# A change to a kernel

A Trainium2 kernel in raw Bass. Each change is traced through the code before it is run; then its result is given, and at the end why.

## The inputs

From the reference program:

~~~python
D_MODEL = 1024
BATCH = 1
SEQ = 2048
DEPTH = 1
CTX_LEN = 256
GRID_W = 64
RMS_EPS = 1e-6
ROPE_BASE = 10000.0
GDN_HEADS = 4
GDN_DK = 128
GDN_DV = 128
GDN_QK_W = GDN_HEADS * GDN_DK
GDN_V_W = GDN_HEADS * GDN_DV
CONV_W = 5
CHUNK = 64
N_DIR = 2
FNET_GROUPS = 4
FNET_GROUP_CH = 64
FNET_W = FNET_GROUPS * FNET_GROUP_CH
NA_HEADS = 4
NA_DH = 64
NA_W = NA_HEADS * NA_DH
WIN_R = 8
WIN_C = 16
N_BRANCH = 3
N_EXPERTS = 16
EC_CAPACITY_FACTOR = 2
D_EXPERT = 1024
IN_SPLITS = (GDN_QK_W, GDN_QK_W, GDN_V_W, GDN_V_W, N_DIR * GDN_HEADS, N_DIR * GDN_HEADS,
             FNET_W, NA_W, NA_W, NA_W, N_BRANCH * D_MODEL)
N_IN = sum(IN_SPLITS)
kernel_name = 'hybrid_gdn_fnet_natten_ec_moe_dit'
_drawn_inputs = setup_inputs
def setup_inputs(seed: int = 0) -> dict:
    key = jax.random.key(seed)
    ks = jax.random.split(key, 26)
    f32 = jnp.float32
    L, D = DEPTH, D_MODEL
    nrm = lambda k, shape, s: jax.random.normal(k, shape, f32) * s
    dt = jnp.exp(jax.random.uniform(ks[11], (L, N_DIR, GDN_HEADS), f32, math.log(1e-3), math.log(1e-1)))
    return {
        'x': nrm(ks[0], (BATCH, SEQ, D), 1.0),
        'c': nrm(ks[1], (BATCH, D), 1.0),
        'ctx': nrm(ks[2], (BATCH, CTX_LEN, D), 1.0),
        'c_ctx': nrm(ks[3], (D,), 1.0),
        'w_mod': nrm(ks[4], (L, D, 6 * D), 0.5 * D ** -0.5),
        'b_mod': nrm(ks[5], (L, 6 * D), 0.01),
        'norm1_w': 1.0 + nrm(ks[6], (L, D), 0.1),
        'norm2_w': 1.0 + nrm(ks[7], (L, D), 0.1),
        'w_in': nrm(ks[8], (L, D, N_IN), D ** -0.5),
        'conv_w': nrm(ks[9], (L, CONV_W, 2 * GDN_QK_W + GDN_V_W), CONV_W ** -0.5),
        'a_log': jnp.log(jax.random.uniform(ks[10], (L, N_DIR, GDN_HEADS), f32, 1.0, 16.0)),
        'dt_bias': dt + jnp.log(-jnp.expm1(-dt)),
        'gdn_norm_w': 1.0 + nrm(ks[12], (L, GDN_DV), 0.1),
        'na_qn_w': 1.0 + nrm(ks[13], (L, NA_DH), 0.1),
        'na_kn_w': 1.0 + nrm(ks[14], (L, NA_DH), 0.1),
        'na_rpb': nrm(ks[15], (L, NA_HEADS, 2 * WIN_R - 1, 2 * WIN_C - 1), 0.1),
        'w_br_a': nrm(ks[16], (L, GDN_V_W, D), GDN_V_W ** -0.5),
        'w_br_b': nrm(ks[17], (L, FNET_W, D), FNET_W ** -0.5),
        'w_br_c': nrm(ks[18], (L, NA_W, D), NA_W ** -0.5),
        'w_out': nrm(ks[19], (L, D, D), D ** -0.5),
        'w_router': nrm(ks[20], (L, D, N_EXPERTS), D ** -0.5),
        'w_e_gate': nrm(ks[21], (L, N_EXPERTS, D, D_EXPERT), D ** -0.5),
        'w_e_up': nrm(ks[22], (L, N_EXPERTS, D, D_EXPERT), D ** -0.5),
        'w_e_down': nrm(ks[23], (L, N_EXPERTS, D_EXPERT, D), D_EXPERT ** -0.5),
    }
def setup_inputs(seed=0):
    import zlib
    import numpy as np
    out = dict(_drawn_inputs(seed))
    spreads = {}
    factors = {'ctx': 4.319,
     'b_mod': 6.684,
     'norm2_w': 3.073,
     'a_log': 4.632,
     'gdn_norm_w': 5.456,
     'na_qn_w': 8.0,
     'na_kn_w': 8.0,
     'na_rpb': 8.0}
    for name, (base, spread) in spreads.items():
        noise = np.random.default_rng([zlib.crc32(name.encode()), seed]).standard_normal(out[name].shape)
        drawn = base * np.exp(spread * noise) if base else spread * noise
        out[name] = __import__('jax').numpy.asarray(drawn.astype(out[name].dtype))
    for name, factor in factors.items():
        out[name] = (out[name] * factor).astype(out[name].dtype)
    return out
~~~

## The kernel

This version passes the check below. Parts that the changes do not touch are left out, as marked.

~~~python
from collections import namedtuple
from contextlib import ExitStack
import numpy as np
import concourse.bass as bass
from concourse import mybir
F32 = mybir.dt.float32
U32 = mybir.dt.uint32
F32R = mybir.dt.float32r
ACT = mybir.ActivationFunctionType
ALU = mybir.AluOpType
AX_X = mybir.AxisListType.X
P = 128
D = 1024
KD = D // P
CTX = 256
SEQ = 2048
T = CTX + SEQ
NT = T // P
CT = CTX // P
LT = SEQ // P
POS = NT + CT
EPS = 1e-6
H = 4
# ... lines 24 to 27 left out
CONVO = CONVW - 2 * PAD
GRID = 64
WR, WC = 8, 16
ROWS = SEQ // GRID
DH = 64
HP = 2
# ... lines 34 to 37 left out
BLOCKS = [(0, CTX)] + [(CTX + 512 * b, 512) for b in range(4)]
NEG = -1e30
C_ID, C_ONE, C_BLK, C_ROT = 0, P, 2 * P, 3 * P
C_DIR = 4 * P
# ... lines 42 to 45 left out
C_FLIP = C_WIN + GRID
C_W = C_FLIP + P
# ... lines 48 to 51 left out
F_W = F_K2 + 2 * P
class Steps:
    def __init__(self, eng, sem, start=0):
        self.eng, self.sem, self.start, self.n = eng, sem, start, 0
    def done(self, ins):
        self.n += 1
        return ins.then_inc(self.sem, 1)
    def settle(self):
        self.eng.wait_ge(self.sem, self.start + self.n)
def hold(eng, sem):
    eng.sem_inc(sem, 1)
def sbuf(nc, c, name, shape, dt=F32):
    return c.enter_context(nc.sbuf_tensor("sb_" + name, shape, dt))
def psum(nc, c, name, shape=(P, 512), dt=F32):
    return c.enter_context(nc.psum_tensor(name, list(shape), dt))
def sems(nc, c, prefix, names):
    made = {n: nc.alloc_semaphore(prefix + "_" + n) for n in names.split()}
    def clear():
        nc.clear_and_free_semaphores(list(made.values()))
# ... lines 71 to 215 stand in the diff
NG = len(TG)
NROT = NB - 1
# ... lines 218 to 221 left out
def windows(eng, window):
    for kind in range(3):
        window((0, kind), (0, kind - 1) if kind > 0 else None, (0, kind - 2) if kind > 1 else None)
    with eng.Fori(1, H) as h:
        for kind in range(3):
# ... lines 227 to 233 stand in the diff
        cv = sbuf(nc, c, "cv", [P, CONVO])
        sl = sbuf(nc, c, "sl", [P, 3, T])
        tt = sbuf(nc, c, "turned", [P, NT, P])
        rs = sbuf(nc, c, "rsb", [P, T])
# ... lines 238 to 256 stand in the diff
                def stores(h):
                    for kind in range(2):
                        sp.wait_ge(s.rot, NROT * (2 * h + kind + 1))
                        store(h, dst[kind], sl[:, kind].rearrange("p (n c) -> p n c", c=P), s_st[kind])
                    for kind in range(2):
                        sp.wait_ge(s.trc, NG * (2 * h + kind + 1))
# ... lines 263 to 278 stand in the diff
                    t = 3 * h + kind
                    t0, wd = BLOCKS[b]
                    if b == 0:
# ... lines 282 to 287 stand in the diff
                    last.then_inc(s.proj, 1)
                def turn_pairs(h, kind, b):
                    r = 2 * h + kind
                    t0, wd = BLOCKS[b + 1]
                    pe.wait_ge(s.nrm, r + 1)
# ... lines 293 to 300 left out
                def transpose(h, kind):
# ... lines 302 to 304 left out
                    else:
                        pe.wait_ge(s.silu, 2 * (3 * h + 3))
                    for j, (n0, cnt) in enumerate(TG):
                        wait(pe, s.trc, NG * m + max(j - 1, 0))
                        for i in range(cnt):
# ... lines 310 to 317 stand in the diff
                            turn_pairs(*two, b - 1)
                    if one and one[1] < 2:
                        sums(*one)
                    if two and two[1] > 0:
                        transpose(*two)
                windows(nc.tensor, window)
# ... lines 324 to 330 stand in the diff
                        t0, wd = BLOCKS[b]
                        if b == 0:
                            wait(act, s.cdone, t - 2)
                        act.wait_ge(s.proj, NB * t + b + 1)
                        at = t0 + PAD * (1 if b == 0 else 2)
                        nc.scalar.activation(raw[:, kind, at:at + wd], ps[:, b % BANKS, 0:wd], ACT.Copy).then_inc(s.rawp, 1)
# ... lines 337 to 355 left out
                def reciprocal_roots(h, kind):
                    r = 2 * h + kind
                    act.wait_ge(s.root, NB * (r + 1))
                    nc.scalar.activation(rs[:], rs[:], ACT.Exp, scale=-0.5).then_inc(s.rec, 1)
                def copy_turned(h, kind):
                    m = 2 * h + kind - 1
                    wait(act, s.stt, 32 * m)
                    for j, (n0, cnt) in enumerate(TG):
# ... lines 364 to 369 stand in the diff
                        activate(*one)
                    if new:
# ... lines 372 to 376 left out
                    if one and one[1] < 2:
                        reciprocal_roots(*one)
# ... lines 379 to 385 stand in the diff
                    if 0 in taps:
                        dve.wait_ge(s.rawp, NB * (t + 2))
                        wait(dve, s.silu, 2 * t)
                        if kind == 1:
                            dve.wait_ge(s.sum, NB * (2 * h + 1))
# ... lines 391 to 404 left out
                def rotate(h, kind, b):
                    t0, wd = BLOCKS[b + 1]
# ... lines 407 to 432 left out
def mixer_inputs(nc, g):
# ... lines 434 to 437 left out
    NORM = [(g.qn[:, j, 512 * b:512 * (b + 1)], 0) for j in range(HP) for b in range(NL)]
# ... lines 439 to 445 left out
        sq = sbuf(nc, c, "sqn", [P, 2, 512])
        rs = sbuf(nc, c, "rsn", [P, 2, 512])
        nw = sbuf(nc, c, "nw", [P, 2])
        ps = psum(nc, c, "z_ps", (P, 5, 512))
        pn = psum(nc, c, "zn_ps")
        pt = psum(nc, c, "zt_ps", (P, 2, 512))
        s = sems(nc, c, "mi", "w0 w1 wt blk blkc ev evc z0 z1 tok vcp acp sq sum root rec nrm st")
        s_w, s_z = [s.w0, s.w1], [s.z0, s.z1]
# ... lines 454 to 469 left out
            def _(pool):
                for n in range(NZ + len(REST)):
                    if n >= 2:
                        pool.wait_ge(s.blk, NL * (n - 1))
                    pool.dma_start(w[:, n % 2], g.w_ch[12 + n if n < NZ else REST[n - NZ][0]]).then_inc(s_w[n % 2], 16)
# ... lines 475 to 531 left out
                def root(i):
                    wd = NORM[i][0].shape[-1]
                    act.wait_ge(s.sum, i + 1)
                    if i >= 2:
                        act.wait_ge(s.nrm, i - 1)
                    nc.scalar.activation(rs[:, i % 2, 0:wd], pn[:, 0:wd], ACT.Sqrt, bias=g.eps[:, 0:1],
                                         scale=1.0 / DH).then_inc(s.root, 1)
# ... lines 539 to 569 left out
        x, y, t, acc = (sbuf(nc, c, "dec" + n, [P, NT, 8]) for n in "xyta")
        gdf = sbuf(nc, c, "gdf", [P, 2, POS, H])
        rows = sbuf(nc, c, "egrow", [POS * H, 2, P])
        ps = psum(nc, c, "dec_ps", (P, 4, POS * H))
        pt = psum(nc, c, "dect_ps")
# ... lines 575 to 577 left out
            def _(sp):
                sp.wait_ge(s.row, 1)
                sp.dma_start(g.eg_d.rearrange("d n h p -> (n h) d p"), rows[:]).then_inc(s.st, 16)
                sp.wait_ge(s.st, 16)
            @block.gpsimd
            def _(pool):
                pool.dma_start(par[:, 0], g.a_log.partition_broadcast(P)).then_inc(s.par, 16)
                pool.dma_start(par[:, 1], g.dt_bias.partition_broadcast(P)).then_inc(s.par, 16)
# ... lines 586 to 650 left out
            def _(pe):
                pe.wait_ge(s.own, 27)
                for d in range(2):
                    for j in range(2):
                        last = nc.tensor.matmul(ps[:, 2 * d + j], g.dirt(d, j), gdf[:, d].rearrange("p n h -> p (n h)"),
                                                start=True, stop=True)
                last.then_inc(s.sum, 1)
                pe.wait_ge(s.ex, 4)
                for d in range(2):
                    last = nc.tensor.transpose(pt[0:POS * H, d * P:(d + 1) * P], g.egc[:, d].rearrange("p n h -> p (n h)"), g.ident)
                last.then_inc(s.tr, 1)
def delta_rule(nc, g):
# ... lines 663 to 667 left out
    HALF = P // 2
# ... lines 669 to 676 left out
        dec, sb, dq, mt, mn, tm, qr, qk, qg, ke, kg, rb, vn, st = map(two, (
            "dec", "sb", "dq", "mt", "mn", "tm", "qr", "qk", "qg", "ke", "kgd", "rb", "vn", "st"))
        pm = [sbuf(nc, c, f"pm{d}", [P, H * HALF + WIDE - HALF]) for d in range(2)]
        after = sbuf(nc, c, "after", [P, 2, P], F32R)
# ... lines 681 to 1057 left out
def wait(eng, sem, value):
    if not isinstance(value, int) or value > 0:
        eng.wait_ge(sem, value)
def attention(nc, g):
# ... lines 1062 to 1064 left out
    KT = KEYS // P
# ... lines 1066 to 1096 left out
    with ExitStack() as c:
# ... lines 1098 to 1102 left out
        pt = sbuf(nc, c, "probs_t", [P, 2, KT, P])
# ... lines 1104 to 1111 left out
        s = sems(nc, c, "at", "v pad z rp sk bt0 qb sc cx add mx nm ex rc tp ptd pta o oe ot ote st0 st1")
        s_st = [s.st0, s.st1]
        with nc.Block() as block:
# ... lines 1115 to 1247 left out
            def _(dve):
# ... lines 1249 to 1261 left out
                def rest(i, k):
# ... lines 1263 to 1280 left out
def fourier(nc, g):
# ... lines 1282 to 1288 left out
    with ExitStack() as c:
        ft = sbuf(nc, c, "ft", [P, F_W])
        zc = sbuf(nc, c, "zc", [P, 2, 4, 512])
        zs = sbuf(nc, c, "zs", [P, 2, 2, 512])
        y = sbuf(nc, c, "yf", [P, 2, 512])
        ybt = sbuf(nc, c, "ybt", [P, 2, SEQ])
# ... lines 1295 to 1301 stand in the diff
        k2c, k2s = (ft[:, F_K2 + j * P:F_K2 + (j + 1) * P] for j in range(2))
        with nc.Block() as block:
# ... lines 1304 to 1309 stand in the diff
                sp.wait_ge(s.zst0, 16 * CH // 2)
                sp.wait_ge(s.zst1, 16 * CH // 2)
# ... lines 1312 to 1320 stand in the diff
                for n in range(N2):
                    wait(pe, s.ae, n - 1)
# ... lines 1323 to 1326 left out
                for q in range(CH):
                    wait(pe, s.m, 4 * (q - 1))
                    a, b = (ab[:, j, 2 * q:2 * q + 2].rearrange("p n c -> p (n c)") for j in range(2))
                    re, im = pz[:, q % 2, 0], pz[:, q % 2, 1]
                    nc.tensor.matmul(re, dft[0], a, start=True, stop=False)
# ... lines 1332 to 1337 stand in the diff
                        wait(pe, s.ye, q - 1)
                        for j in range(2):
# ... lines 1340 to 1342 left out
                    if q:
# ... lines 1344 to 1348 left out
                        last.then_inc(s.pq, 1)
            @block.scalar
            def _(act):
                for n in range(N2):
# ... lines 1353 to 1358 stand in the diff
                    nc.scalar.activation(y[:, q % 2], pa[:, q % 2], ACT.Copy).then_inc(s.ye, 1)
            @block.vector
            def _(dve):
                v = nc.vector
                for q in range(CH):
                    u = q % 2
                    dve.wait_ge(s.pz, q + 1)
                    wait(dve, s.zz, 2 * (q - 1))
                    tw = [t[:, 2 * q:2 * q + 2, None].broadcast_to([P, 2, FN]) for t in (twc, tws)]
# ... lines 1368 to 1373 stand in the diff
                        k1 = (2 * q + j) * LO
                        out = ybt[:].rearrange("p a (k t) -> p a k t", t=N1)[:, :, :, k1:k1 + LO]
                        v.tensor_copy(out, pq[:, q % 2, j * FN:(j + 1) * FN].rearrange("p (a k t) -> p a k t", a=2, t=LO)).then_inc(s.qe, 1)
            @block.gpsimd
            def _(pool):
                for q in range(CH):
                    u = q % 2
                    pool.wait_ge(s.m, 4 * q + 4)
                    wait(pool, (s.zst0, s.zst1)[u], 16 * (q // 2))
                    nc.gpsimd.tensor_tensor(zs[:, u, 0], zc[:, u, 0], zc[:, u, 1], ALU.subtract).then_inc(s.zz, 1)
                    nc.gpsimd.tensor_tensor(zs[:, u, 1], zc[:, u, 2], zc[:, u, 3], ALU.add).then_inc(s.zz, 1)
def merge(nc, g):
    NBK = SEQ // 512
    BT = 512 // P
    NBR = 3
# ... lines 1389 to 1391 left out
    with ExitStack() as c:
# ... lines 1393 to 1401 left out
        pr = sbuf(nc, c, "prm", [P, NBR, 512])
# ... lines 1403 to 1405 left out
        pn = [psum(nc, c, f"pnm{n}") for n in range(2)]
        s = sems(nc, c, "me", "cst ldo ldh w0 w1 w2 w3 wh wl hh hl oh ol osum sq sum root rec oa gate sig br prod add y y0 y1 held")
        s_w, s_y = [s.w0, s.w1, s.w2, s.w3], [s.y0, s.y1]
        scans = [of[:, d].rearrange("p (b h i) -> p b h i", b=BT, h=H) for d in range(2)]
        roots, squares = (of[:, d].rearrange("p (h t) -> p h t", h=H) for d in range(2))
# ... lines 1411 to 1426 left out
            def _(sp):
                sp.dma_start(gnw[:], g.gdn_norm).then_inc(s.cst, 16)
                with nc.sync.Fori(0, NBK) as b:
                    with nc.sync.Fori(0, KD) as j:
                        m = b * KD + j
                        at = nc.sync.snap(j + 0)
                        for n in range(NC):
                            sp.wait_ge(s.wl, NC * m + n + 1)
                            sp.dma_start(w[:, n], g.w_br[at] if n == WB else g.w_gates[at, :, n]).then_inc(s_w[n], 16)
# ... lines 1436 to 1513 left out
                def square(b):
                    act.wait_ge(s.osum, b + 1)
                    a(squares, ob[:, 0:H], ACT.Square).then_inc(s.sq, 1)
                def root(b, heads):
                    for h in heads:
                        act.wait_ge(s.sum, H * b + h + 1)
                        a(roots[:, h], pn[h % 2][:], ACT.Sqrt, bias=g.eps[:, 0:1], scale=1.0 / DK).then_inc(s.root, 1)
# ... lines 1521 to 1634 left out
        rows = sbuf(nc, c, "rowsm", [P, 3, D])
# ... lines 1636 to 1639 left out
        st = sbuf(nc, c, "stat", [P, 2])
        po = [[psum(nc, c, f"po{u}{n}") for n in range(2)] for u in range(2)]
        pt = [psum(nc, c, f"ptp{n}") for n in range(2)]
# ... lines 1643 to 1645 left out
        s_ld, s_x, s_st = [s.y0, s.y1], [s.x0, s.x1], [s.st0, s.st1]
# ... lines 1647 to 1662 left out
                def load_x(t, u):
                    wait(sp, s_st[u], 16 * (t - u))
                    sp.dma_start(xt[:, u], g.x[bass.ds(t * P, P)]).then_inc(s_x[u], 16)
# ... lines 1666 to 1683 left out
            def _(pool):
                with nc.gpsimd.Fori(0, LT // 2) as i:
                    for u in range(2):
                        at = nc.gpsimd.snap(i * 2 * P + u * P)
                        pool.wait_ge(s.h2, 2 * i + u + 1)
                        hold(pool, s.held)
                        pool.dma_start(g.out[bass.ds(at, P)], xt[:, u]).then_inc(s_st[u], 16)
                        pool.dma_start(g.h2_d[bass.ds(at, P)], h2[:, u]).then_inc(s_st[u], 16)
                for u in range(2):
                    pool.wait_ge(s_st[u], 16 * LT)
# ... lines 1694 to 1827 left out
        ps = psum(nc, c, "aff_ps", (P, 2, 512))
        pt = psum(nc, c, "ct_ps")
# ... lines 1830 to 1833 left out
            def _(act):
                act.wait_ge(s.own, 2)
                nc.scalar.activation(g.logits, g.logits, ACT.Exp).then_inc(s.ex, 1)
                for q in range(2):
                    act.wait_ge(s.tr, q + 1)
                    nc.scalar.activation(aff[:, q * 512:(q + 1) * 512], ps[0:2 * E, q], ACT.Copy).then_inc(s.trc, 1)
# ... lines 1840 to 1904 left out
def experts(nc, g):
    NF = FE // P
    NW = 3 * NF
    HALF = CAP // P
    RAW, CUT = NW // 2, NF
# ... lines 1910 to 1925 left out
        py = [[psum(nc, c, f"ey{a}{n}") for n in range(2)] for a in range(HALF)]
        s = sems(nc, c, "ex", "cst pick ga0 ga1 tr xh xl used wh wl sig hid hh hl yb sc0 sc1 held " + " ".join(f"w{n}" for n in range(RAW)))
        s_w = list(s[-RAW:])
# ... lines 1929 to 2120 left out
    for half in range(2):
# ... lines 2122 to 2127 left out
        before, after = (l <= m, l > m) if d == 0 else (l >= m, l < m)
        at = C_DIR + d * N_DIRT * P
# ... lines 2130 to 2139 left out
    j, col = i[:, None] % GRID, np.arange(GRID)[None, :]
# ... lines 2141 to 2149 left out
    n2 = SEQ // P
# ... lines 2151 to 2161 left out
    rope = np.stack([np.cos(ang), np.sin(ang)], axis=1).astype(np.float32)
# ... lines 2163 to 2169 left out
def layouts(i):
# ... lines 2171 to 2173 left out
    def tiles(m):
# ... lines 2175 to 2177 left out
    part = [w_in[:, a:b] for a, b in zip(cuts[:-1], cuts[1:])]
# ... lines 2179 to 2190 left out
        "w_ch": tiles(np.concatenate([q, k, v, z, qn, kn, u], axis=1)),
# ... lines 2192 to 2206 left out
def shared(tensors):
    class Shared(namedtuple("Tensors", list(tensors))):
        pass
# ... lines 2210 to 2215 stand in the diff
    "v_d": (T, 2 * P),
    "h2_d": (SEQ, D),
# ... lines 2218 to 2225 left out
def program(nc, g, stages=99):
    with ExitStack() as c:
        consts = sbuf(nc, c, "consts_sb", [P, C_W])
        eps = sbuf(nc, c, "eps_sb", [P, 1])
        g.eps = eps[:]
        g.ident, g.ones, g.blk, g.rot = (consts[:, at:at + P] for at in (C_ID, C_ONE, C_BLK, C_ROT))
        g.window = consts[:, C_WIN:C_WIN + GRID]
        g.flip = consts[:, C_FLIP:C_FLIP + P]
        g.dirt = lambda d, j: consts[:, C_DIR + (d * N_DIRT + j) * P:C_DIR + (d * N_DIRT + j + 1) * P]
        g.level = lambda d, lev: consts[:, C_LEV + (d * N_LEV + lev) * P:C_LEV + (d * N_LEV + lev + 1) * P]
# ... lines 2236 to 2250 stand in the diff
            mixer_inputs(nc, g)
            if stages >= 2.5:
# ... lines 2253 to 2262 left out
        g.top_idx = sbuf(nc, c, "top_idx", [P, CAP // P, E], U32)[:]
        merge(nc, g)
# ... lines 2265 to 2282 stand in the diff
    nc = bacc.Bacc("TRN2", target_bir_lowering=False, num_devices=1)
    arrays = {"in_" + n: a for n, a in layouts({n: np.asarray(a) for n, a in inputs.items()}).items()}
# ... lines 2285 to 2291 left out
~~~

## The check

Each version is built for the chip and then run in the instruction-level simulator with its race detector on. The run must end, and the outputs must be finite and agree with the reference within bounds. A version can fail by a data race, a semaphore race, a deadlock, NaN or inf, wrong values, a read of memory that it has not written, or a refusal by the build. The simulator fills memory that was never written with NaN and refuses most reads of bytes that still belong to an earlier tile.

## Change 1, to the kernel above

~~~diff
--- before.py
+++ after.py
@@ -71,145 +71,6 @@
         nc.all_engine_barrier()
     c.callback(clear)
     return namedtuple("Semaphores", list(made))(**made)
-def modulation(nc, g):
-    SLOTS = 6
-    with ExitStack() as c:
-        cc = sbuf(nc, c, "cc", [P, KD, 2])
-        cs = sbuf(nc, c, "cs", [P, KD, 2])
-        csb = sbuf(nc, c, "csb", [P, KD, P])
-        wcol = sbuf(nc, c, "wcol", [P, KD, 2 * D])
-        bcol = sbuf(nc, c, "bcol", [P, 2 * KD])
-        n1 = sbuf(nc, c, "n1", [P, KD])
-        wrow = sbuf(nc, c, "wrow", [P, SLOTS, 2 * D])
-        rows = sbuf(nc, c, "rows", [P, 4, D])
-        brow = sbuf(nc, c, "brow", [P, 4 * D])
-        n2 = sbuf(nc, c, "n2", [P, D])
-        ps = psum(nc, c, "mod_ps", (P, 8, 512))
-        s = sems(nc, c, "mod", "small srow wcol silu bc col row fin rowfin st used " + " ".join(f"w{n}" for n in range(SLOTS)))
-        s_w = list(s[-SLOTS:])
-        pcol = ps[:, 0, 0:4 * KD].rearrange("p (m s) -> p m s", s=2)
-        with nc.Block() as block:
-            @block.sync
-            def _(sp):
-                sp.dma_start(cc[:], g.cc).then_inc(s.small, 16)
-                sp.dma_start(bcol[:], g.b_mod_col).then_inc(s.small, 16)
-                sp.dma_start(n1[:], g.norm1).then_inc(s.small, 16)
-                sp.dma_start(wcol[:], g.w_mod_col).then_inc(s.wcol, 16)
-                for k in range(2 * KD):
-                    wait(sp, s.used, k - SLOTS + 1)
-                    sp.dma_start(wrow[:, k % SLOTS], g.w_mod_row[k]).then_inc(s_w[k % SLOTS], 16)
-                sp.wait_ge(s.rowfin, 9)
-                sp.dma_start(g.rows_d, rows[:]).then_inc(s.st, 16)
-                sp.wait_ge(s.st, 16)
-            @block.gpsimd
-            def _(pool):
-                pool.dma_start(brow[:], g.b_mod_row.partition_broadcast(P)).then_inc(s.srow, 16)
-                pool.dma_start(n2[:], g.norm2.partition_broadcast(P)).then_inc(s.srow, 16)
-            @block.scalar
-            def _(act):
-                act.wait_ge(s.small, 48)
-                nc.scalar.activation(cs[:], cc[:], ACT.Silu).then_inc(s.silu, 1)
-            @block.tensor
-            def _(pe):
-                pe.wait_ge(s.silu, 1)
-                pe.wait_ge(s.wcol, 16)
-                for m in range(2 * KD):
-                    for k in range(KD):
-                        last = nc.tensor.matmul(pcol[:, m], wcol[:, k, m * P:(m + 1) * P], cs[:, k],
-                                                start=(k == 0), stop=(k == KD - 1))
-                last.then_inc(s.col, 1)
-                pe.wait_ge(s.bc, 1)
-                pe.wait_ge(s.fin, 3)
-                for half in range(2):
-                    for k in range(KD):
-                        n = half * KD + k
-                        pe.wait_ge(s_w[n % SLOTS], 16 * (n // SLOTS + 1))
-                        for j in range(4):
-                            last = nc.tensor.matmul(ps[:, half * 4 + j], csb[:, k], wrow[:, n % SLOTS, j * 512:(j + 1) * 512],
-                                                    start=(k == 0), stop=(k == KD - 1))
-                        last.then_inc(s.used, 1)
-                    last = None
-            @block.vector
-            def _(dve):
-                own = Steps(dve, s.fin)
-                dve.wait_ge(s.silu, 1)
-                nc.vector.tensor_copy(csb[:], cs[:, :, 0:1].broadcast_to([P, KD, P])).then_inc(s.bc, 1)
-                dve.wait_ge(s.small, 48)
-                dve.wait_ge(s.srow, 32)
-                dve.wait_ge(s.col, 1)
-                own.done(nc.vector.tensor_tensor(g.mod1[:, 0], pcol[:, 0:KD], bcol[:, 0:KD, None].broadcast_to([P, KD, 2]), ALU.add))
-                own.done(nc.vector.tensor_tensor(g.mod1[:, 1], pcol[:, KD:], bcol[:, KD:, None].broadcast_to([P, KD, 2]), ALU.add))
-                own.settle()
-                own.done(nc.vector.scalar_tensor_tensor(g.mod1[:, 1], g.mod1[:, 1], 1.0, n1[:, :, None].broadcast_to([P, KD, 2]),
-                                                        ALU.add, ALU.mult))
-                own = Steps(dve, s.rowfin)
-                for half in range(2):
-                    dve.wait_ge(s.used, (half + 1) * KD)
-                    for j in range(half * 4, half * 4 + 4):
-                        own.done(nc.vector.tensor_tensor(rows[:, j // 2, (j % 2) * 512:(j % 2 + 1) * 512], ps[:, j],
-                                                         brow[:, j * 512:(j + 1) * 512], ALU.add))
-                own.settle()
-                own.done(nc.vector.scalar_tensor_tensor(rows[:, 2], rows[:, 2], 1.0, n2[:], ALU.add, ALU.mult))
-def first_norm(nc, g):
-    with ExitStack() as c:
-        sq = sbuf(nc, c, "sq", [P, 2, KD, 512])
-        rs = sbuf(nc, c, "rs", [P, 2, 512])
-        ps = psum(nc, c, "n_ps", (P, 2, 512))
-        s = sems(nc, c, "n1", "ld0 ld1 ld2 ld3 ld4 sq sum root rec mul h st")
-        ld = [s.ld0, s.ld1, s.ld2, s.ld3, s.ld4]
-        with nc.Block() as block:
-            @block.sync
-            def _(sp):
-                for b, (t0, w) in enumerate(BLOCKS):
-                    sp.dma_start(g.hT[:, :, t0:t0 + w], g.xT[:, :, t0:t0 + w]).then_inc(ld[b], 16)
-                for b, (t0, w) in enumerate(BLOCKS):
-                    sp.wait_ge(s.h, KD * (b + 1))
-                    if b:
-                        sp.dma_start(g.h_d[:, :, t0:t0 + w], g.hT[:, :, t0:t0 + w]).then_inc(s.st, 16)
-                sp.wait_ge(s.st, 16 * (len(BLOCKS) - 1))
-            @block.scalar
-            def _(act):
-                def square(b):
-                    t0, w = BLOCKS[b]
-                    act.wait_ge(ld[b], 16)
-                    wait(act, s.sum, b - 1)
-                    nc.scalar.activation(sq[:, b % 2, :, 0:w], g.hT[:, :, t0:t0 + w], ACT.Square).then_inc(s.sq, 1)
-                def root(b):
-                    w = BLOCKS[b][1]
-                    act.wait_ge(s.sum, b + 1)
-                    wait(act, s.mul, b - 1)
-                    nc.scalar.activation(rs[:, b % 2, 0:w], ps[:, b % 2, 0:w], ACT.Sqrt, bias=g.eps[:, 0:1], scale=1.0 / D).then_inc(s.root, 1)
-                def modulate(b):
-                    t0, w = BLOCKS[b]
-                    act.wait_ge(s.mul, b + 1)
-                    which = 1 if b == 0 else 0
-                    for k in range(KD):
-                        nc.scalar.activation(g.hT[:, k, t0:t0 + w], g.hT[:, k, t0:t0 + w], ACT.Identity,
-                                             bias=g.mod1[:, 0, k, which:which + 1],
-                                             scale=g.mod1[:, 1, k, which:which + 1]).then_inc(s.h, 1)
-                for b in range(len(BLOCKS) + 2):
-                    if b < len(BLOCKS):
-                        square(b)
-                    if 0 < b <= len(BLOCKS):
-                        root(b - 1)
-                    if b > 1:
-                        modulate(b - 2)
-            @block.tensor
-            def _(pe):
-                for b, (t0, w) in enumerate(BLOCKS):
-                    pe.wait_ge(s.sq, b + 1)
-                    wait(pe, s.root, b - 1)
-                    for k in range(KD):
-                        last = nc.tensor.matmul(ps[:, b % 2, 0:w], g.ones, sq[:, b % 2, k, 0:w], start=(k == 0), stop=(k == KD - 1))
-                    last.then_inc(s.sum, 1)
-            @block.vector
-            def _(dve):
-                for b, (t0, w) in enumerate(BLOCKS):
-                    dve.wait_ge(s.root, b + 1)
-                    nc.vector.reciprocal(rs[:, b % 2, 0:w], rs[:, b % 2, 0:w]).then_inc(s.rec, 1)
-                    dve.wait_ge(s.rec, b + 1)
-                    nc.vector.tensor_tensor(g.hT[:, :, t0:t0 + w], g.hT[:, :, t0:t0 + w],
-                                            rs[:, b % 2, None, 0:w].broadcast_to([P, KD, w]), ALU.mult).then_inc(s.mul, 1)
 BANKS = 3
 NB = len(BLOCKS)
 TG = [(j, min(4, NT - j)) for j in range(0, NT, 4)]
@@ -227,7 +88,7 @@
             window((h, kind), (h - (kind == 0), (kind + 2) % 3), (h - (kind < 2), (kind + 1) % 3))
     window(None, (H - 1, 2), (H - 1, 1))
     window(None, None, (H - 1, 2))
-def delta_inputs(nc, g):
+def delta_inputs(nc, g, consts, eps):
     with ExitStack() as c:
         w = sbuf(nc, c, "wq", [P, 3, KD, P])
         raw = sbuf(nc, c, "raw", [P, 3, CONVW])
@@ -238,19 +99,64 @@
         rope = sbuf(nc, c, "ropeb", [P, 2, SEQ])
         tmp = sbuf(nc, c, "tmp", [P, 512])
         cw = sbuf(nc, c, "cw", [P, H, 3, CONV])
+        cc = sbuf(nc, c, "cc", [P, KD, 2])
+        cs = sbuf(nc, c, "cs", [P, KD, 2])
+        bcol = sbuf(nc, c, "bcol", [P, 2 * KD])
+        n1 = sbuf(nc, c, "n1", [P, KD])
+        wrow = sbuf(nc, c, "wrow", [P, 2, 512])
+        acc = sbuf(nc, c, "acc", [P, 2, 512])
+        flat_sl, flat_tt = sl[:].rearrange("p a t -> p (a t)"), tt[:].rearrange("p n c -> p (n c)")
+        wcol = [flat_sl[:, i * 2 * D:(i + 1) * 2 * D] for i in range(3)] + [flat_tt[:, 0:2 * D], rs[:, 0:2 * D]]
+        SLOTS = len(wcol)
+        sqr = rope[:].rearrange("p a t -> p (a t)").rearrange("p (u k t) -> p u k t", u=2, k=4)
+        cols = cv[0:2, 0:2 * D]
         ps = psum(nc, c, "p_ps", (P, BANKS, 512))
         pn = psum(nc, c, "pn_ps", (P, 2, 512))
         pr = psum(nc, c, "pr_ps")
         pt = psum(nc, c, "pt_ps", (P, 2, 512))
-        s = sems(nc, c, "di", "w0 w1 w2 tab zero conv proj rawp cdone silu sq sum root rec nrm perm mul rot tr trc stq stk stv stt")
+        s = sems(nc, c, "di", "w0 w1 w2 tab zero conv proj rawp cdone silu sq sum root rec nrm perm mul rot tr trc stq stk stv stt "
+                 "small cst rest wc0 wc1 wc2 wc3 wc4 x0 x1 x2 x3 x4 eps sc used rowe colt mod nsq nadd nsumh nln nrs nmul ha hd hst "
+                 "wr0 wr1 part scaled as0 as1")
         s_w = [s.w0, s.w1, s.w2]
+        s_wc, s_x = [s.wc0, s.wc1, s.wc2, s.wc3, s.wc4], [s.x0, s.x1, s.x2, s.x3, s.x4]
+        s_wr, s_as = [s.wr0, s.wr1], [s.as0, s.as1]
+        prow = [ps[0:2, 0], ps[0:2, 1], ps[0:2, 2], pr[0:2]]
+        pcol = pt[:, 0, 0:4 * KD].rearrange("p (m s) -> p m s", s=2)
+        KH = KD // 2
+        nrs = acc
         s_st = [s.stq, s.stk]
         dst = (g.q_d, g.k_d, g.kt_d, g.vt_d)
         with nc.Block() as block:
             @block.sync
             def _(sp):
+                def load_x(b):
+                    t0, wd = BLOCKS[b]
+                    sp.dma_start(g.hT[:, :, t0:t0 + wd], g.xT[:, :, t0:t0 + wd]).then_inc(s_x[b], 16)
+                sp.dma_start(cc[:], g.cc).then_inc(s.small, 16)
+                for k in range(KD):
+                    if k == SLOTS:
+                        sp.dma_start(consts[:, 0:C_DIR], g.consts[:, 0:C_DIR]).then_inc(s.cst, 16)
+                        sp.dma_start(bcol[:], g.b_mod_col).then_inc(s.small, 16)
+                        sp.dma_start(n1[:], g.norm1).then_inc(s.small, 16)
+                        load_x(0)
+                    if k >= SLOTS:
+                        sp.wait_ge(s.used, k - SLOTS + 1)
+                    sp.dma_start(wcol[k % SLOTS], g.w_mod_col[:, k]).then_inc(s_wc[k % SLOTS], 16)
+                load_x(1)
+                sp.dma_start(w[:, 0], g.w_ch[0]).then_inc(s_w[0], 16)
+                for b in range(2, NB):
+                    load_x(b)
+                for kind in range(1, 3):
+                    sp.dma_start(w[:, kind], g.w_ch[kind * H]).then_inc(s_w[kind], 16)
                 sp.dma_start(cw[:], g.conv_w).then_inc(s.tab, 16)
+                sp.dma_start(consts[:, C_DIR:C_W], g.consts[:, C_DIR:C_W]).then_inc(s.rest, 16)
+                sp.wait_ge(s.nsumh, 2 * NB)
                 sp.dma_start(rope[:], g.rope).then_inc(s.tab, 16)
+                for b, (t0, wd) in enumerate(BLOCKS):
+                    if b:
+                        sp.wait_ge(s.ha, KH * (b + 1))
+                        sp.wait_ge(s.hd, KH * (b + 1))
+                        sp.dma_start(g.h_d[:, :, t0:t0 + wd], g.hT[:, :, t0:t0 + wd]).then_inc(s.hst, 16)
                 def store(h, tensor, src, sem):
                     sp.dma_start(tensor[0:NT, :, h].rearrange("n p c -> p n c"), src).then_inc(sem, 16)
                     sp.dma_start(tensor[NT:POS, :, h].rearrange("n p c -> p n c"), src[:, 0:CT]).then_inc(sem, 16)
@@ -263,16 +169,53 @@
                         store(h, dst[2 + kind], tt[:], s.stt)
                 with nc.sync.Fori(0, H) as h:
                     stores(h)
-                for sem, n in ((s.stq, 32 * H), (s.stk, 32 * H), (s.stt, 64 * H)):
+                for sem, n in ((s.stq, 32 * H), (s.stk, 32 * H), (s.stt, 64 * H), (s.hst, 16 * (NB - 1)), (s.rest, 16)):
                     sp.wait_ge(sem, n)
             @block.gpsimd
             def _(pool):
-                for kind in range(3):
-                    pool.dma_start(w[:, kind], g.w_ch[kind * H]).then_inc(s_w[kind], 16)
-                with nc.gpsimd.Fori(0, H - 1) as h:
-                    for kind in range(3):
-                        pool.wait_ge(s.proj, NB * (3 * h + kind + 1))
-                        pool.dma_start(w[:, kind], g.w_ch[kind * H + h + 1]).then_inc(s_w[kind], 16)
+                def add_squares(b):
+                    wd = BLOCKS[b][1]
+                    for j in range(2):
+                        pool.wait_ge(s.nsq, 2 * b + j + 1)
+                        nc.gpsimd.tensor_tensor(sqr[:, j, 0:2, 0:wd], sqr[:, j, 0:2, 0:wd], sqr[:, j, 2:4, 0:wd],
+                                                ALU.add).then_inc(s.nadd, 1)
+                def load_row(i):
+                    k, at = i % KD, i // KD * 512
+                    pool.dma_start(wrow[:, i % 2], g.w_mod_row[at // (2 * D) * KD + k][:, at % (2 * D):at % (2 * D) + 512]).then_inc(s_wr[i % 2], 16)
+                def row_part(i):
+                    k, j = i % KD, i // KD
+                    dst = acc[:, j % 2]
+                    pool.wait_ge(s_wr[i % 2], 16 * (i // 2 + 1))
+                    if k == 0:
+                        if j < 2:
+                            pool.wait_ge(s.nmul, 2 * NB)
+                        if j >= 2:
+                            pool.wait_ge(s_as[j % 2], 16 * (j // 2))
+                        nc.gpsimd.tensor_scalar(dst, wrow[:, i % 2], cs[:, k, 0:1], None, ALU.mult).then_inc(s.part, 1)
+                    else:
+                        nc.gpsimd.tensor_scalar(wrow[:, i % 2], wrow[:, i % 2], cs[:, k, 0:1], None, ALU.mult).then_inc(s.scaled, 1)
+                        pool.wait_ge(s.part, i)
+                        pool.wait_ge(s.scaled, i - j)
+                        nc.gpsimd.tensor_tensor(dst, wrow[:, i % 2], dst, ALU.add).then_inc(s.part, 1)
+                    pool.wait_ge(s.part, i + 1)
+                    if i + 2 < ROWP:
+                        load_row(i + 2)
+                    if k == KD - 1:
+                        pool.dma_start(g.rowp_d[:, j * 512:(j + 1) * 512], dst).then_inc(s_as[j % 2], 16)
+                ROWP = 8 * KD
+                for b in range(NB):
+                    add_squares(b)
+                tiles = [(h, kind) for h in range(H - 1) for kind in range(3)]
+                load_row(0)
+                load_row(1)
+                done = 0
+                for n, (h, kind) in enumerate(tiles):
+                    pool.wait_ge(s.proj, NB * (3 * h + kind + 1))
+                    pool.dma_start(w[:, kind], g.w_ch[kind * H + h + 1]).then_inc(s_w[kind], 16)
+                    for i in range(ROWP * n // len(tiles), ROWP * (n + 1) // len(tiles)):
+                        row_part(i)
+                for u in range(2):
+                    pool.wait_ge(s_as[u], 16 * 4)
             @block.tensor
             def _(pe):
                 def project(h, kind, b):
@@ -282,6 +225,9 @@
                         pe.wait_ge(s_w[kind], 16 * h + 16)
                     bb, back = before(b)
                     pe.wait_ge(s.rawp, NB * (t + 1 - back) + bb + 1)
+                    if isinstance(t, int) and t == 0:
+                        pe.wait_ge(s.ha, KH * (b + 1))
+                        pe.wait_ge(s.hd, KH * (b + 1))
                     for k in range(KD):
                         last = nc.tensor.matmul(ps[:, b % BANKS, 0:wd], w[:, kind, k], g.hT[:, k, t0:t0 + wd],
                                                 start=(k == 0), stop=(k == KD - 1))
@@ -310,8 +256,39 @@
                             last = nc.tensor.transpose(pt[:, j % 2, i * P:(i + 1) * P],
                                                        sl[:, kind, (n0 + i) * P:(n0 + i + 1) * P], g.ident)
                         last.then_inc(s.tr, 1)
+                def mod_rows():
+                    pe.wait_ge(s.sc, 1)
+                    for k in range(KD):
+                        pe.wait_ge(s_wc[k % SLOTS], 16 * (k // SLOTS + 1))
+                        for j in range(4):
+                            last = nc.tensor.matmul(prow[j], cs[:, k], wcol[k % SLOTS][:, j * 512:(j + 1) * 512],
+                                                    start=(k == 0), stop=(k == KD - 1))
+                        last.then_inc(s.used, 1)
+                def mod_columns():
+                    pe.wait_ge(s.rowe, 4)
+                    for m in range(2 * KD):
+                        last = nc.tensor.transpose(pcol[:, m], cols[:, m * P:(m + 1) * P], g.ident[0:2, 0:2])
+                    last.then_inc(s.colt, 1)
+                def norm_sums(b):
+                    wd = BLOCKS[b][1]
+                    wait(pe, s.nln, b - 1)
+                    for j in range(2):
+                        pe.wait_ge(s.nadd, 2 * b + j + 1)
+                        for i in range(2):
+                            last = nc.tensor.matmul(pn[:, b % 2, 0:wd], g.ones, sqr[:, j, i, 0:wd],
+                                                    start=(j == 0 and i == 0), stop=(j == 1 and i == 1))
+                        last.then_inc(s.nsumh, 1)
                 def window(new, one, two):
+                    if new and not one:
+                        mod_rows()
+                        pe.wait_ge(s.cst, 16)
+                        norm_sums(0)
+                        mod_columns()
+                        norm_sums(1)
+                        norm_sums(2)
                     for b in range(NB):
+                        if new and not one and 0 < b < 3:
+                            norm_sums(b + 2)
                         if new:
                             project(*new, b)
                         if two and two[1] < 2 and b > 0:
@@ -324,7 +301,30 @@
             @block.scalar
             def _(act):
                 act.sem_inc(s.rawp, NB)
-                act.wait_ge(s.zero, 1)
+                act.wait_ge(s.small, 16)
+                nc.scalar.activation(cs[:], cc[:], ACT.Silu).then_inc(s.sc, 1)
+                def squares(b):
+                    t0, wd = BLOCKS[b]
+                    act.wait_ge(s_x[b], 16)
+                    for j in range(2):
+                        wait(act, s.nsumh, 2 * (b - 1) + j + 1)
+                        nc.scalar.activation(sqr[:, j, :, 0:wd], g.hT[:, j * KH:(j + 1) * KH, t0:t0 + wd], ACT.Square).then_inc(s.nsq, 1)
+                def inverse_root(b):
+                    t0, wd = BLOCKS[b]
+                    act.wait_ge(s.nsumh, 2 * b + 2)
+                    wait(act, s.nmul, 2 * (b - 1))
+                    nc.scalar.activation(nrs[:, b % 2, 0:wd], pn[:, b % 2, 0:wd], ACT.Ln, bias=g.eps[:, 0:1], scale=1.0 / D).then_inc(s.nln, 1)
+                    act.wait_ge(s.nln, b + 1)
+                    nc.scalar.activation(nrs[:, b % 2, 0:wd], nrs[:, b % 2, 0:wd], ACT.Exp, scale=-0.5).then_inc(s.nrs, 1)
+                def modulate(b):
+                    t0, wd = BLOCKS[b]
+                    which = 1 if b == 0 else 0
+                    act.wait_ge(s.mod, 3)
+                    act.wait_ge(s.nmul, 2 * b + 1)
+                    for k in range(KH):
+                        nc.scalar.activation(g.hT[:, k, t0:t0 + wd], g.hT[:, k, t0:t0 + wd], ACT.Identity,
+                                             bias=g.mod1[:, 0, k, which:which + 1],
+                                             scale=g.mod1[:, 1, k, which:which + 1]).then_inc(s.ha, 1)
                 def copy_raw(h, kind, blocks):
                     t = 3 * h + kind
                     for b in blocks:
@@ -364,6 +364,24 @@
                         act.wait_ge(s.tr, NG * m + j + 1)
                         nc.scalar.activation(tt[:, n0:n0 + cnt], pt[:, j % 2, 0:cnt * P], ACT.Copy).then_inc(s.trc, 1)
                 def window(new, one, two):
+                    if new and not one:
+                        squares(0)
+                        for j in range(2):
+                            act.wait_ge(s.used, KD)
+                            nc.scalar.activation(cols[:, j * 512:(j + 1) * 512], prow[j], ACT.Copy).then_inc(s.rowe, 1)
+                        act.wait_ge(s.eps, 1)
+                        for b in range(1, NB + 2):
+                            if b < NB:
+                                squares(b)
+                            if b == NB + 1:
+                                act.wait_ge(s.zero, 1)
+                                copy_raw(*new, (0,))
+                            if b > 1:
+                                modulate(b - 2)
+                            if b <= NB:
+                                inverse_root(b - 1)
+                        copy_raw(*new, range(1, NB))
+                        return
                     if new:
                         copy_raw(*new, range(BANKS))
                     if one:
@@ -379,7 +397,30 @@
                 windows(nc.scalar, window)
             @block.vector
             def _(dve):
+                nc.vector.memset(eps[:], EPS).then_inc(s.eps, 1)
                 nc.vector.memset(raw[:], 0.0).then_inc(s.zero, 1)
+                for j in range(2, 4):
+                    dve.wait_ge(s.used, KD)
+                    nc.vector.tensor_copy(cols[:, j * 512:(j + 1) * 512], prow[j]).then_inc(s.rowe, 1)
+                own = Steps(dve, s.mod)
+                dve.wait_ge(s.small, 48)
+                dve.wait_ge(s.colt, 1)
+                own.done(nc.vector.tensor_tensor(g.mod1[:, 0], pcol[:, 0:KD], bcol[:, 0:KD, None].broadcast_to([P, KD, 2]), ALU.add))
+                own.done(nc.vector.tensor_tensor(g.mod1[:, 1], pcol[:, KD:], bcol[:, KD:, None].broadcast_to([P, KD, 2]), ALU.add))
+                own.settle()
+                own.done(nc.vector.scalar_tensor_tensor(g.mod1[:, 1], g.mod1[:, 1], 1.0, n1[:, :, None].broadcast_to([P, KD, 2]),
+                                                        ALU.add, ALU.mult))
+                own.settle()
+                for b, (t0, wd) in enumerate(BLOCKS):
+                    which = 1 if b == 0 else 0
+                    dve.wait_ge(s.nrs, b + 1)
+                    for j in range(2):
+                        part = g.hT[:, j * KH:(j + 1) * KH, t0:t0 + wd]
+                        nc.vector.tensor_tensor(part, part, nrs[:, b % 2, None, 0:wd].broadcast_to([P, KH, wd]), ALU.mult).then_inc(s.nmul, 1)
+                    dve.wait_ge(s.nmul, 2 * b + 2)
+                    for k in range(KH, KD):
+                        nc.vector.tensor_scalar(g.hT[:, k, t0:t0 + wd], g.hT[:, k, t0:t0 + wd], g.mod1[:, 1, k, which:which + 1],
+                                                g.mod1[:, 0, k, which:which + 1], ALU.mult, ALU.add).then_inc(s.hd, 1)
                 dve.wait_ge(s.tab, 32)
                 def convolve(h, kind, taps):
                     t = 3 * h + kind
@@ -1295,7 +1336,10 @@
         pa = psum(nc, c, "fa_ps", (P, 2, 512))
         pz = psum(nc, c, "fz_ps", (P, 2, 2, 512))
         pq = psum(nc, c, "fq_ps", (P, 2, 512))
-        s = sems(nc, c, "fo", "ft pa ae pz m zz zst0 zst1 re py ye pq qe st")
+        rows = sbuf(nc, c, "rows", [P, 4, D])
+        s = sems(nc, c, "fo", "ft pa ae pz m zz zst0 zst1 re py ye pq qe st rp rb rsum row")
+        parts, n2 = ybt[:].rearrange("p a t -> p (a t)"), y[:].rearrange("p a t -> p (a t)")
+        flat_rows = rows[:].rearrange("p a d -> p (a d)")
         c4 = ft[:, F_C4:F_C4 + FN]
         dft = [ft[:, F_N1 + j * P:F_N1 + (j + 1) * P] for j in range(3)]
         twc, tws = (ft[:, F_TW + j * N2:F_TW + (j + 1) * N2] for j in range(2))
@@ -1304,6 +1348,9 @@
             @block.sync
             def _(sp):
                 sp.dma_start(ft[:], g.ftab).then_inc(s.ft, 16)
+                sp.dma_start(parts, g.rowp_d).then_inc(s.rp, 16)
+                sp.dma_start(flat_rows, g.b_mod_row.partition_broadcast(P)).then_inc(s.rb, 16)
+                sp.dma_start(n2, g.norm2.partition_broadcast(P)).then_inc(s.rb, 16)
                 for q in range(CH):
                     sp.wait_ge(s.zz, 2 * q + 2)
                     sp.dma_start(g.z2_d[:, :, 2 * q:2 * q + 2].rearrange("s k n c -> k s (n c)"), zs[:, q % 2]).then_inc((s.zst0, s.zst1)[q % 2], 16)
@@ -1312,9 +1359,11 @@
                 for n in range(N2):
                     for j in range(2):
                         sp.dma_start(zin[n * LO:(n + 1) * LO, j], g.z2_d[j, :, n].rearrange("(h l) c -> l h c", l=LO)).then_inc(s.re, 16)
+                sp.wait_ge(s.row, 9)
+                sp.dma_start(g.rows_d, rows[:]).then_inc(s.st, 16)
                 sp.wait_ge(s.qe, 2 * HI // 2)
                 sp.dma_start(g.yb_d.rearrange("(a p) t -> p a t", p=P), ybt[:]).then_inc(s.st, 16)
-                sp.wait_ge(s.st, 16)
+                sp.wait_ge(s.st, 32)
             @block.tensor
             def _(pe):
                 pe.wait_ge(s.ft, 16)
@@ -1332,6 +1381,10 @@
                     nc.tensor.matmul(re, dft[2], b, start=False, stop=True)
                     nc.tensor.matmul(im, dft[0], b, start=True, stop=False)
                     nc.tensor.matmul(im, dft[1], a, start=False, stop=True).then_inc(s.pz, 1)
+                pe.wait_ge(s.rp, 16)
+                for j in range(8):
+                    wait(pe, s.row, j - 1)
+                    nc.tensor.matmul(pq[:, j % 2], g.ones, parts[:, j * 512:(j + 1) * 512], start=True, stop=True).then_inc(s.rsum, 1)
                 pe.wait_ge(s.re, 16 * 2 * N2)
                 for q in range(HI // 2 + 1):
                     if q < HI // 2:
@@ -1353,6 +1406,7 @@
                     act.wait_ge(s.pa, n + 1)
                     nc.scalar.activation(ab[:, :, n].rearrange("p s (a x) -> p a s x", a=2),
                                          pa[:, n % 2].rearrange("p (a s x) -> p a s x", a=2, s=2), ACT.Copy).then_inc(s.ae, 1)
+                act.wait_ge(s.row, 9)
                 for q in range(HI // 2):
                     act.wait_ge(s.py, q + 1)
                     wait(act, s.pq, q - 1)
@@ -1368,6 +1422,13 @@
                     for j, (part, t) in enumerate(((0, 0), (1, 1), (1, 0), (0, 1))):
                         v.tensor_tensor(zc[:, u, j].rearrange("p (n c) -> p n c", n=2), pz[:, u, part].rearrange("p (n c) -> p n c", n=2),
                                         tw[t], ALU.mult).then_inc(s.m, 1)
+                dve.wait_ge(s.rb, 32)
+                for j in range(8):
+                    dve.wait_ge(s.rsum, j + 1)
+                    at = slice(j * 512, (j + 1) * 512)
+                    v.tensor_tensor(flat_rows[:, at], pq[:, j % 2], flat_rows[:, at], ALU.add).then_inc(s.row, 1)
+                dve.wait_ge(s.row, 8)
+                v.scalar_tensor_tensor(rows[:, 2], rows[:, 2], 1.0, n2, ALU.add, ALU.mult).then_inc(s.row, 1)
                 for q in range(HI // 2):
                     dve.wait_ge(s.pq, q + 1)
                     for j in range(2):
@@ -2210,6 +2271,7 @@
     return Shared(**tensors)
 SCRATCH = {
     "rows_d": (P, 4, D),
+    "rowp_d": (P, 4 * D),
     "h_d": (P, KD, T),
     "q_d": (POS, P, H, P), "k_d": (POS, P, H, P), "kt_d": (POS, P, H, P), "vt_d": (POS, P, H, P),
     "z_d": (H, P, SEQ),
@@ -2236,15 +2298,10 @@
         g.beta, g.egc, g.esb, g.gdl = (sbuf(nc, c, n, [P, 2, POS, H])[:] for n in ("beta", "egc", "esb", "gdl"))
         g.gdh = sbuf(nc, c, "gdh", [P, 2, POS, H], F32R)[:]
         g.ab = sbuf(nc, c, "ab", [P, NT, 16])[:]
-        load_tables(nc, g, consts, eps)
         with ExitStack() as c1:
             g.mod1 = sbuf(nc, c1, "mod1", [P, 2, KD, 2])[:]
-            modulation(nc, g)
             g.hT = sbuf(nc, c1, "hT", [P, KD, T])[:]
-            first_norm(nc, g)
-            if stages < 2:
-                return
-            delta_inputs(nc, g)
+            delta_inputs(nc, g, consts, eps)
             g.qn = sbuf(nc, c1, "qn", [P, HP, SEQ])[:]
             g.kn = sbuf(nc, c1, "kn", [P, HP, T])[:]
             g.uT = sbuf(nc, c1, "uT", [P, 2, SEQ])[:]
@@ -2265,18 +2322,6 @@
         project_out(nc, g)
         choose(nc, g)
         experts(nc, g)
-def load_tables(nc, g, consts, eps):
-    with ExitStack() as c:
-        s = sems(nc, c, "tab", "ld eps")
-        with nc.Block() as block:
-            @block.sync
-            def _(sp):
-                sp.dma_start(consts[:], g.consts).then_inc(s.ld, 16)
-                sp.wait_ge(s.ld, 16)
-            @block.vector
-            def _(dve):
-                nc.vector.memset(eps[:], EPS).then_inc(s.eps, 1)
-                dve.wait_ge(s.eps, 1)
 def kernel(**inputs):
     import concourse.bacc as bacc
     from concourse.bass_utils import run_bass_kernel_spmd
~~~

### Trace

1. Hunks in order.
- `modulation` and `first_norm` are removed, with the waits that held their DMAs and stages apart.
- `delta_inputs` takes `consts, eps` and gains `cc, cs, bcol, n1, wrow, acc`. `wcol` aliases `sl`, `tt` and `rs`; `sqr` aliases `rope`; `cols` aliases `cv`; `prow` and `pcol` lie in `ps`, `pr` and `pt`. Many semaphores are added, and `s.small` is now in this set.
- SP: loads of `cc`, eight `wcol` slices over 5 slots, tables, x, `w`, a late `rope`, and stores of `h_d`.
- Pool: `add_squares`, `row_part` and the `w` refills.
- PE: `mod_rows`, `mod_columns`, `norm_sums`, and new waits in `project`.
- ACT: Silu, squares, Ln/Exp, modulate and a new first window.
- DVE: eps memset, columns, mod1, normalisation.
- `fourier`: `rows`, plus row sums in `pq`, `ybt` and `y`.
- `SCRATCH` gains `rowp_d`; `load_tables` goes.

2. Column weights. SP loads k=0..4 freely. From k=5 it waits `s.used` for k-4, so slot 0 is refilled after its matmuls. PE waits 16 for k=0..4 and 32 for k=5..7, each slot having its own semaphore. The slots hold 2048 floats: `sl` has 6912 for three, `tt` and `rs` have 2304 each. ACT and DVE both wait `s.used` 8 before later stages rewrite those buffers. The aliasing holds.

3. Does the wait on `cc` name only `cc`? SP begins `sp.dma_start(cc[:], g.cc).then_inc(s.small, 16)`, then issues five `wcol` loads without a wait. At k=5 the branch `if k == SLOTS:` comes before `if k >= SLOTS: sp.wait_ge(s.used, ...)`. So `consts`, `bcol` (`s.small`, 16) and `n1` (`s.small`, 16) also go out with nothing waited. Three DMAs counting on `s.small` can be in flight together.

4. ACT does `act.wait_ge(s.small, 16)` and reads `cc` in the Silu. The Trainium skill, in "DMA: Bandwidth & Descriptors", says that a DMA's engines each post +1 as they finish, that completion is not FIFO per issuing engine, and that two in-flight DMAs on one semaphore can fill each other's count. Example: 12 increments from `cc` and 4 from `bcol` make 16 while part of `cc` is missing. Nothing stops `bcol` before `cc` completes: SP's first wait, on `s.used`, comes after both. In the removed code the same three loads shared `small`, but every reader waited for 48, the full total. The new wait at 16 is a threshold that different increments can meet. This is a finding.

5. Do other new counts share that form? `s.tab` is waited at 32 for two DMAs, `s.rb` at 32 for two, `s.st` in `fourier` at 32 for two, and `s.hst` at 64 for four: all totals. `s.rowe` comes from ACT and DVE and is waited at 4, a total. `s_wr`: load i+2 follows the wait for load i. `s_as`: store j+2 follows the wait for store j. `s_w[0]` gets SP's load, then Pool's only after `proj`. DVE's `s.small` 48 is a total. Only the 16 is partial.

6. Norm pipeline, for a cycle. ACT b=1: squares(1) needs `nsumh` 1 and 2, from norm_sums(0). Then mod_columns needs `rowe` 4, which ACT and DVE have already supplied. ACT b=4: squares(4) needs `nsumh` 7 and 8, from norm_sums(3), after project(0). That needs `ha` 4, given by modulate(0) at b=2, and `hd` 4, given by DVE. ACT b=5: inverse_root(4) needs norm_sums(4), after project(1); `ha` 8 comes at b=3. At b=6 copy_raw(0) needs `proj` 1, and project(3) can then proceed. No cycle appears. `before` is left out; its rawp wait at b=3 is taken as block 0.

7. `sqr` against `rope`: the table DMA follows `sp.wait_ge(s.nsumh, 2 * NB)`, after every PE read. `acc` is also `nrs`; Pool waits `nmul` 10 before slots 0 and 1 are overwritten, by which time DVE has read both. `pcol` in `pt` is read before `s.mod` 3, long before the transposes of k and v. `cols` in `cv` is read before `colt`, which DVE awaits before convolving.

8. `row_part`: i=0 writes part 1. i=1 scales, waits part 1 and scaled 1, and adds. i=8 (j=1, k=0) starts slot 1. i=9 waits scaled 8, and the prior scalings are seven, so 8 includes its own. i=63 waits scaled 56. Load i+2 follows part i+1. The final `s_as` is 64 each, four stores. `cs` reaches Pool through `sc`, PE and `proj`. All operands are SBUF, legal for Pool.

9. `fourier`: row matmul j waits `row` j-1, so the bank's previous read is done. ACT waits `row` 9 before `y` is overwritten, hence PE's later use of `pq` follows too, and DVE writes `ybt` only after that. `parts` is 4096 floats and `n2` is 1024, both matching. `rowp_d` is complete before the previous block ends.

10. Space in `delta_inputs`. The buffers come to 12288+27720+9224+27648+9216+9216+16384+2048+240 = 113984, taking CONVW as 2310 from the placement offsets. New buffers add 8416, giving 122400. hT 73728, mod1 128, five gate arrays 3200, `ab` 1152 and eps 4 make 200612. `consts` is 2816 plus 1024 per pair of direction or level tiles. Against about 212,800 that leaves room for nine such pairs. `N_DIRT` and `N_LEV` are left out, so the total cannot be closed; a refusal stays possible, though the small slot sizes suggest a fitted budget.

11. Weighing. The certain fault in the printed lines is the partial count on `s.small`: the wait at 16 can be met by increments of `cc`, `bcol` and `n1` mixed. It is at the very start, before any other data is used. The same fault leaves the Silu's read of `cc` unordered, but the checker is expected to name the semaphore first. Space is the second risk; the remaining pipeline looks sound. The forecast is a semaphore race.

Verdict before the run: it fails with a semaphore race (chance of passing: 20 in 100).

### Result

The version failed with a semaphore race.

~~~text
SemaphoreRace: SP (I-59) increments semaphore 124:di_small from 16 to 32 and is not ordered after Activation (I-1315)'s wait for it >= 16, which can be met by SP (I-52) (incremented it to 16) and also by this update: on hardware the wait may pass after either.
~~~

## Trying a fix

Steps 3, 4 and 11 already found it: I-52 is the load of `cc`, I-59 by SP's issue order that of `bcol`, and I-1315 ACT's `act.wait_ge(s.small, 16)`. The repair gives `cc` its own semaphore and lowers DVE's total on `s.small` from 48 to 32.

~~~diff
--- before.py
+++ after.py
@@ -117,5 +117,5 @@
         s = sems(nc, c, "di", "w0 w1 w2 tab zero conv proj rawp cdone silu sq sum root rec nrm perm mul rot tr trc stq stk stv stt "
                  "small cst rest wc0 wc1 wc2 wc3 wc4 x0 x1 x2 x3 x4 eps sc used rowe colt mod nsq nadd nsumh nln nrs nmul ha hd hst "
-                 "wr0 wr1 part scaled as0 as1")
+                 "wr0 wr1 part scaled as0 as1 ccld")
         s_w = [s.w0, s.w1, s.w2]
         s_wc, s_x = [s.wc0, s.wc1, s.wc2, s.wc3, s.wc4], [s.x0, s.x1, s.x2, s.x3, s.x4]
@@ -133,5 +133,5 @@
                     t0, wd = BLOCKS[b]
                     sp.dma_start(g.hT[:, :, t0:t0 + wd], g.xT[:, :, t0:t0 + wd]).then_inc(s_x[b], 16)
-                sp.dma_start(cc[:], g.cc).then_inc(s.small, 16)
+                sp.dma_start(cc[:], g.cc).then_inc(s.ccld, 16)
                 for k in range(KD):
                     if k == SLOTS:
@@ -302,5 +302,5 @@
             def _(act):
                 act.sem_inc(s.rawp, NB)
-                act.wait_ge(s.small, 16)
+                act.wait_ge(s.ccld, 16)
                 nc.scalar.activation(cs[:], cc[:], ACT.Silu).then_inc(s.sc, 1)
                 def squares(b):
@@ -404,5 +404,5 @@
                     nc.vector.tensor_copy(cols[:, j * 512:(j + 1) * 512], prow[j]).then_inc(s.rowe, 1)
                 own = Steps(dve, s.mod)
-                dve.wait_ge(s.small, 48)
+                dve.wait_ge(s.small, 32)
                 dve.wait_ge(s.colt, 1)
                 own.done(nc.vector.tensor_tensor(g.mod1[:, 0], pcol[:, 0:KD], bcol[:, 0:KD, None].broadcast_to([P, KD, 2]), ALU.add))
~~~

Only the load of `cc` raises `s.ccld`, so ACT's 16 is its full total; `bcol` and `n1` make DVE's 32, again a total. DVE reads no `cc`, and one more semaphore should fit. The other printed DMA waits use totals or serialised loads. What remains is a fault that the early stop hid, such as in the left-out lines or the values. The build got past allocation, which rules out space. Chance of passing: 85 in 100.

The patched version stopped with an error in the simulator.

~~~text
RuntimeError: Attempt to update semaphore #100 di_w0 in software dma but it must start at 0 and instead its value is 16
~~~

### A second try, on top of the first

The first fault is gone, and another that it hid shows. A software DMA found `di_w0` at 16, but its semaphore must start at 0. The change moved the first `w` loads to SP, whose `sp.dma_start(w[:, 0], g.w_ch[0]).then_inc(s_w[0], 16)` raises it to 16. After `s.proj` reaches 5, Pool refills `w[:, 0]` with its first DMA on that semaphore. The Trainium skill, in "DMA: Bandwidth & Descriptors", asks for a dedicated semaphore that is 0 at first DMA use. `w1` and `w2` have the same slip. The repair gives SP's three loads their own semaphores and leaves `s_w` to Pool. PE then waits 16 on SP's for head 0 and `16 * h` on Pool's afterwards, since Pool's h-th refill serves head h. Pool's `s_wr` and `s_as` are already its own.

~~~diff
--- before.py
+++ after.py
@@ -117,7 +117,8 @@
         s = sems(nc, c, "di", "w0 w1 w2 tab zero conv proj rawp cdone silu sq sum root rec nrm perm mul rot tr trc stq stk stv stt "
                  "small cst rest wc0 wc1 wc2 wc3 wc4 x0 x1 x2 x3 x4 eps sc used rowe colt mod nsq nadd nsumh nln nrs nmul ha hd hst "
-                 "wr0 wr1 part scaled as0 as1 ccld")
+                 "wr0 wr1 part scaled as0 as1 ccld wf0 wf1 wf2")
         s_w = [s.w0, s.w1, s.w2]
         s_wc, s_x = [s.wc0, s.wc1, s.wc2, s.wc3, s.wc4], [s.x0, s.x1, s.x2, s.x3, s.x4]
+        s_wf = [s.wf0, s.wf1, s.wf2]
         s_wr, s_as = [s.wr0, s.wr1], [s.as0, s.as1]
         prow = [ps[0:2, 0], ps[0:2, 1], ps[0:2, 2], pr[0:2]]
@@ -144,9 +145,9 @@
                     sp.dma_start(wcol[k % SLOTS], g.w_mod_col[:, k]).then_inc(s_wc[k % SLOTS], 16)
                 load_x(1)
-                sp.dma_start(w[:, 0], g.w_ch[0]).then_inc(s_w[0], 16)
+                sp.dma_start(w[:, 0], g.w_ch[0]).then_inc(s_wf[0], 16)
                 for b in range(2, NB):
                     load_x(b)
                 for kind in range(1, 3):
-                    sp.dma_start(w[:, kind], g.w_ch[kind * H]).then_inc(s_w[kind], 16)
+                    sp.dma_start(w[:, kind], g.w_ch[kind * H]).then_inc(s_wf[kind], 16)
                 sp.dma_start(cw[:], g.conv_w).then_inc(s.tab, 16)
                 sp.dma_start(consts[:, C_DIR:C_W], g.consts[:, C_DIR:C_W]).then_inc(s.rest, 16)
@@ -223,5 +224,8 @@
                     t0, wd = BLOCKS[b]
                     if b == 0:
-                        pe.wait_ge(s_w[kind], 16 * h + 16)
+                        if isinstance(h, int) and h == 0:
+                            pe.wait_ge(s_wf[kind], 16)
+                        else:
+                            pe.wait_ge(s_w[kind], 16 * h)
                     bb, back = before(b)
                     pe.wait_ge(s.rawp, NB * (t + 1 - back) + bb + 1)
~~~

Each semaphore of the `w` loads now has one issuing engine and, for Pool, starts at 0. `windows` passes the integer 0 for head 0 and the loop value from 1 on, so the counts are 16, 32 and 48 against three refills. Each refill still follows `s.proj`, hence PE's wait for the previous tile. Three more semaphores should fit. The risk is a further fault in the later overlap of Pool, ACT and DVE, or in the row sums in `fourier`. Chance of passing: 79 in 100.

The patched version passed the check.

The run confirms that the two patches together let the version end with agreeing outputs; it was not run on a chip. They cure both faults: ACT's 16 on `s.ccld` counts the load of `cc` alone, and Pool's refills begin on semaphores that SP never raises. No load or overlap is given up, just four more semaphores. The messages named `di_small` and `di_w0`; that `w1` and `w2` had the slip follows from the code, and no run tested their part alone.

## Why change 1 failed

The rule for the first fault is in the Trainium skill's "DMA: Bandwidth & Descriptors": two DMAs in flight on one semaphore fill each other's count. The removed `modulation` shared `small` among the same three loads, but both its readers waited for the full total.

The run after that cure showed a second fault. The same page says that a semaphore for DMA must be 0 at first DMA use, and the simulator holds a software DMA to that. Before the change Pool issued the first `w` loads and the refills alike, so each `s_w` started at 0 for its software DMAs. The change gave the first loads to SP, on the same semaphores. Ordering the refill after `s.proj` does not help, for the rule is about the value.

On a chip the first fault could do harm: engines finish independently and completion is not FIFO per issuing engine, so early `bcol` or `n1` completions can fill the count while part of `cc` is missing. The Silu would then read stale bytes. Not run on a chip.

The trace in hindsight. Steps 3 and 4 decided the first fault, and they hold. The second was within reach of step 5, which saw SP's load and then Pool's on `s_w[0]` and passed them on their order; that order holds, but the step did not ask what value Pool's first software DMA finds. Step 11 called the remaining pipeline sound, which was wrong: the second fault lay in it. Step 6 took the left-out `before` as block 0 for b=3. Step 10 left the space total open for want of `N_DIRT` and `N_LEV`; the results settle that, since the version was built and reached the race detector. The patches do not touch the norm pipeline waits of step 6, and the patched version ran to its end, which agrees with the finding of no cycle.

To carry over. When merged stages put several DMA loads on one semaphore, compare every wait on it with the total that can be in flight. A wait for less than that total is safe only if each increment that it does not count is ordered after the wait, or after the increments that it counts; otherwise the wrong load can meet it. When a load moves to another engine, check also that each semaphore of a software DMA is still 0 at its first use.
